# A change to a kernel

A Trainium2 kernel in raw Bass. Each change is traced through the code before it is run; then its result is given, and at the end why.

## The inputs

From the reference program:

~~~python
D_MODEL = 1024
BATCH = 1
SEQ = 128
DEPTH = 2
DEC_BATCH = 1
DEC_SEQ = 512
PAST_LEN = 128
GRID_W = 64
HEAD_DIM = 64
N_BRANCH = 4
BRANCH_DIM = D_MODEL // N_BRANCH
NA_HEADS = BRANCH_DIM // HEAD_DIM
NA_WIN_H = 8
NA_WIN_W = 16
NA_QCOLS = 16
NA_KCOLS = 32
SWA_Q_HEADS = BRANCH_DIM // HEAD_DIM
SWA_KV_HEADS = 2
SWA_WINDOW = 128
SWA_BLOCK = 128
FNET_GROUPS = 4
FNET_GROUP_DIM = BRANCH_DIM // FNET_GROUPS
DIFF_HEADS = 4
DIFF_V_DIM = BRANCH_DIM // DIFF_HEADS
DIFF_QK_DIM = DIFF_V_DIM // 2
D_FF = ((-(-8 * D_MODEL // 3)) + 255) // 256 * 256
Q_BLOCK = 128
ROPE_BASE = 10000.0
NORM_EPS = 1e-6
NEG_INF = -1e30
NA_W = NA_HEADS * HEAD_DIM
SWA_QW = SWA_Q_HEADS * HEAD_DIM
SWA_KW = SWA_KV_HEADS * HEAD_DIM
FNET_W = FNET_GROUPS * FNET_GROUP_DIM
DIFF_QKW = DIFF_HEADS * 2 * DIFF_QK_DIM
DIFF_VW = DIFF_HEADS * DIFF_V_DIM
SPLIT_SIZES = (NA_W, NA_W, NA_W, SWA_QW, SWA_KW, SWA_KW, FNET_W, DIFF_QKW, DIFF_QKW, DIFF_VW)
kernel_name = "hybrid_flow_prefix_step"
~~~

The reference program's inputs, by name, type and shape:

~~~text
x_prompt: float32 [1, 128, 1024]
x_sample: float32 [1, 512, 1024]
cache_na_kv: float32 [1, 2, 2, 128, 4, 64]
cache_swa_kv: float32 [1, 2, 2, 128, 2, 64]
cache_diff_kv: float32 [1, 2, 2, 128, 4, 64]
c: float32 [1, 1024]
c_ctx: float32 [1024]
norm1_g: float32 [2, 1024]
norm2_g: float32 [2, 1024]
ada_w: float32 [2, 1024, 6144]
ada_b: float32 [2, 6144]
w_in: float32 [2, 1024, 2304]
na_rpb: float32 [2, 4, 15, 31]
swa_sink: float32 [2, 4]
diff_lambda: float32 [2, 4, 32]
diff_subln_g: float32 [2, 64]
w_branch: float32 [2, 4, 256, 1024]
w_gate: float32 [2, 1024, 4096]
b_gate: float32 [2, 4096]
w_o: float32 [2, 1024, 1024]
w_ffn_in: float32 [2, 1024, 5632]
w_ffn_out: float32 [2, 2816, 1024]
final_norm_g: float32 [1024]
~~~

## The kernel

This version passes the check below. Parts that the changes do not touch are left out, as marked.

~~~python
from contextlib import ExitStack
import math
import numpy as np
import concourse.bass as bass
from concourse import mybir
F32 = mybir.dt.float32
F32R = mybir.dt.float32r
ALU = mybir.AluOpType
ACT = mybir.ActivationFunctionType
AX = mybir.AxisListType
P = 128
DM = 1024
KD = DM // P
NCTX, NLAT = 128, 512
T = NCTX + NLAT
TH = T // 2
TILES = T // P
L = 2
DFF = 2816
HD = 64
GRID_W = 64
PAST = 128
KEYS = NLAT + PAST
# ... lines 24 to 26 left out
SC_DIFF = 32 ** -0.5
NA_Q, SWA_Q, DIFF_Q, NA_K, DIFF_K, SWA_K = 0, 2, 4, 6, 8, 10
IN_A, IN_B = 10, 8
QK = IN_A + 1
V_NA, V_SWA, V_DIFF = 0, 256, 384
NBR = 4
FA, FB = 12, 10
N_GATE = KD * NBR
# ... lines 35 to 41 left out
W_IN, GATE, W_O, FF_A, OUT_A, FF_B, OUT_B = range(7)
ADA_A, ADA_B = 0, 48
AG_E, AG_L = 2, 4
# ... lines 45 to 53 left out
NP = len(PAIRS)
F_OF = [sum(1 if k == "df" else 2 for k, _, _ in PAIRS[:p]) for p in range(NP + 1)]
NF = F_OF[NP]
BRANCH_ORDER = (2, 0, 1, 3)
STEPS = KD + 2
TURN_NA, TURN_SWA, TURN_DF = 11, 21, NP
def step_order():
    first = NBR * KD - KD
# ... lines 62 to 65 left out
def fill_plan():
    order, at, fill = step_order(), 0, {}
    def take(p, place, n):
        nonlocal at
        fill[p, place] = order[at:at + n]
        at += n
    take(0, "f", 1)
    take(0, "a", KD - 1)
    take(0, "z", 2)
    for p in range(1, NP):
        kind, t, _ = PAIRS[p]
        take(p, "a", 1)
        if p in (TURN_NA, TURN_SWA):
            take(p, "x", 2)
# ... lines 80 to 88 stand in the diff
def gates_in(p, place):
# ... lines 90 to 95 stand in the diff
    b, kd = BRANCH_ORDER[n // KD], n % KD
    return b, kd, NBR * kd + b
def span_of(kind, t):
    if t is None:
        return 0, 0
# ... lines 101 to 106 left out
def build(nc, xT, ada, adb, win, wgu, wo, wff, wfa, wfb, vec, cond, fgv, cst, rope, dft, bias, ckT, cvt,
          yT, okT, ovt):
    with ExitStack() as ctx:
        def sem(name):
            return ctx.enter_context(nc.semaphore(name))
        def at(off, name, shape, dt=F32):
            return nc.alloc_sbuf_tensor_at(name, shape, dt, offset=off)
# ... lines 114 to 118 left out
        TB = 4 * T
        a_, b_, c_, e_, d_ = room(QK * TB), room(2 * KD * TB), room(TILES * 640 * 4), room(8 * TB), room(KD * TB)
        pts_, ck_ = room(2 * TB), room(5 * PAST * 4)
        prob_, sp_, cv_, bt_ = room(2 * (KEYS + 1) * 4), room(2 * (KEYS + 1) * 4), room(640 * 4), room(2 * KEYS * 4)
        x = at(a_, "x", [P, KD, T])
        rstd, sqacc = at(a_ + KD * TB, "rstd", [P, T]), at(a_ + (KD + 1) * TB, "sqacc", [P, T])
        qk = at(a_, "qk", [P, QK, T])
        H = at(b_, "H", [P, 2, KD, T], F32R)
        adae = at(b_, "adae", [P, 2 * AG_E, 4, KD * P])
        V = at(c_, "V", [P, TILES, 640])
        G = at(c_, "G", [P, 2, FA, T], F32R)
        BR = at(e_, "BR", [P, 2, 4, T], F32R)
        dfs = at(e_, "dfs", [P, 4, 2 * NLAT])
        mg = at(d_, "mg", [P, KD, T])
        xn = mg
        ft, ftp = at(d_, "ft", [P, 2, 2, NLAT]), at(d_ + 16 * NLAT, "ftp", [P, 2, 2, NCTX])
        fs = at(d_, "fs", [P, 2, NS])
        rp = [at(e_ + 2 * TB, "rp0", [P, 2, NLAT]), at(e_ + 6 * TB, "rp1", [P, 2, NLAT])]
        pts, ck = at(pts_, "pts", [P, 2, KEYS]), at(ck_, "ck", [P, 5, PAST])
# ... lines 138 to 144 stand in the diff
        tmp = at(room(4 * TB), "tmp", [P, 4, T])
        wst = at(room(2 * FA * P * 4), "wst", [P, 2, FA * P])
        wr = at(room(4 * FA * P * 4), "wr", [P, 2, 2, FA * P], F32R)
        con = at(room(NCC * 4), "con", [P, NCC])
        cds = at(room(KD * 32 * 4), "cds", [P, KD, 32])
# ... lines 150 to 160 left out
        ssq, srt = st[:, 20:40], st[:, 40:60]
        sel = st[:, 80:82]
        xs = nc.dram_tensor("xs", (P, KD, T), F32, kind="Internal").ap()
        lp = [ctx.enter_context(nc.psum_tensor(f"lp{i}", [P, 2, 512], F32)) for i in range(2)]
        ss = [ctx.enter_context(nc.psum_tensor(f"ss{i}", [P, 2, 512], F32)) for i in range(2)]
# ... lines 166 to 171 left out
        ld_a = [sem(f"ld_a{i}") for i in range(2 * AG_E)]
        ld_m, ld_m2, ada_round = sem("ld_m"), sem("ld_m2"), sem("ada_round")
# ... lines 174 to 182 left out
        split = sem("split")
        a_hi = sem("a_hi")
# ... lines 185 to 188 left out
        v_f = sem("v_f")
# ... lines 190 to 204 left out
        sub_a, sub_s, sub_d = sem("sub_a"), sem("sub_s"), sem("sub_d")
# ... lines 206 to 210 left out
        PER_VF = 1 + KD // 2 + KD
        S_H1, S_MG, S_H2, S_GA, S_GB = range(5)
        HI0, PER_HI = {S_MG: 0, S_GA: KD, S_GB: KD + FA}, KD + FA + FB
# ... lines 214 to 221 left out
        def behind(l, stage, j, s):
            last = SLOTS[stage] // 2 - 1
            if not isinstance(j, int) or j < last:
                return l, stage, j + 1, s
            return (l, stage + 1, 0, s) if stage < OUT_B else (l + 1, W_IN, 0, s) if l + 1 < L else None
        ident, ones = con[:, C_ID:C_ID + P], con[:, C_ONE:C_ONE + P]
        class Own:
            def __init__(self, eng, s):
                self.eng, self.s, self.n = eng, s, 0
            def mark(self, ins):
                self.n += 1
                ins.then_inc(self.s, 1)
            def wait(self):
                self.eng.wait_ge(self.s, self.n)
# ... lines 236 to 243 stand in the diff
            i = c // 4 - 1
            return groups_in(l)[i] if c % 4 == 0 and 0 <= i < len(groups_in(l)) else None
        def rounds_late(l):
            return 2 * AG_E + l * ROUNDS
        def rounds_next(l):
            return rounds_late(l) + 2 * AG_L
# ... lines 250 to 252 left out
        def _(sy):
# ... lines 254 to 259 left out
            def weight(l, stage, src, j, s, skip=0):
                n = l * PER_SLOT + SLOT0[stage] // 2 + j
                sy.wait_ge(w_lo[s], 1 + n)
                sy.dma_start(wst[:, s, 0:UNITS[stage] * P], src[l, 2 * j + s + skip]).then_inc(ld_w[s], 16)
# ... lines 264 to 267 left out
            def quad(l, first, r, n):
                sy.wait_ge(ada_round, n)
                sy.dma_start(sm[:], adb[l, bass.ds(first + 4 * r, 4)].rearrange("c p k -> p c k")).then_inc(ld_m, 16)
# ... lines 271 to 283 left out
            for i in range(2 * AG_E):
# ... lines 285 to 287 left out
                sy.dma_start(adae[:, i], adb[0, 4 * i:4 * i + 4].rearrange("c p k -> p c k")).then_inc(ld_a[i], 16)
            for l in range(L):
                for c in range(2, IN_A + IN_B):
                    weight(l, W_IN, win, c // 2, c % 2)
                    i = (c - 3) // 2
                    if c % 2 and c >= 3 and i < 2 * len(groups_in(l)):
                        rnd = 2 * groups_in(l)[0] + i
# ... lines 295 to 301 left out
                sy.wait_ge(ada_round, rounds_late(l) + 2 * AG_L - 2)
# ... lines 303 to 323 left out
                    sy.wait_ge(st_x, 16 * KD * l)
                for k in range(KD):
                    if ahead + k < N_GATE:
                        job_weight(l, ahead + k)
                    sy.dma_start(x[:, k, :], (xs if l else xT)[:, k, :]).then_inc(ld_x, 16)
# ... lines 329 to 336 stand in the diff
                if l + 1 < L:
                    for s in range(2):
                        weight(l, FF_A, wff, 0, s)
                    sy.wait_ge(drained[0], 1 + l * PER_DR + D0[W_O])
                    for r in range(2 * AG_E):
# ... lines 342 to 351 left out
                for stage, src in ((OUT_A, wfa), (FF_B, wff), (OUT_B, wfb)):
                    j0 = 0
                    if stage == OUT_B and l + 1 < L:
# ... lines 355 to 359 left out
                        for t, ready, rnd in ((sm, ld_m, 0), (smh, ld_m2, 1)):
                            sy.dma_start(t[:], adb[l + 1, 8 * AG_E + 4 * rnd:8 * AG_E + 4 * rnd + 4].rearrange("c p k -> p c k"))\
                                .then_inc(ready, 16)
# ... lines 363 to 365 left out
                    if stage == OUT_A and l + 1 < L:
                        sy.wait_ge(mod_out, AG_L * (l + 1))
# ... lines 368 to 383 left out
        def _(pe):
            def product(out, w, act, k, first, last):
                for i, (wi, ai) in enumerate(((0, 0), (0, 1), (1, 0))):
                    for h in range(2):
                        mm = pe.matmul(out[:, h, 0:TH], w[wi], act[:, ai, k, h * TH:(h + 1) * TH],
                                       start=first and i == 0, stop=last and i == 2)
                return mm
            def weight_unit(s, n):
                return [wr[:, s, i, n * P:(n + 1) * P] for i in range(2)]
            def chunk(l, stage, j, s, act, kk, ready=None, halfway=None):
                pe.wait_ge(drained[s], 1 + l * PER_DR + D0[stage] + j)
                for n, k in enumerate(kk):
                    if halfway is not None and n == len(kk) // 2:
# ... lines 397 to 403 stand in the diff
                    weights(l, stage, 0, s)
                    pe.wait_ge(drained[s], 1 + l * PER_DR + D0[stage])
                both = 5
                for k, s in [(k, s) for k in range(both) for s in range(2)] + [(k, s) for s in range(2) for k in range(both, KD)]:
                    if s == 0:
                        pe.wait_ge(split, l * PER_SPL + SP0[ready] + k + 1)
                    mm = product(lp[s], weight_unit(s, k), H, k, k == 0, k == KD - 1)
                    if k == KD - 1:
                        mm.then_inc(lin[s], 1)
            def weights(l, stage, j, s):
                pe.wait_ge(w_lo[s], 1 + l * PER_SLOT + SLOT0[stage] // 2 + j + 1)
            def fill(l, p, place):
                for n, k in FILL.get((p, place), ()):
                    s = n % 2
                    if k < KD:
# ... lines 419 to 421 left out
                        mm = product(lp[0], weight_unit(s, k), H, k, k == 0, k == KD - 1)
                        if k == KD - 1:
                            mm.then_inc(lin[0], 1)
                    else:
# ... lines 426 to 428 left out
                        mm = product(lp[1], weight_unit(s, k), BR, 2 * (n // KD % 2) + k - KD, k == KD, k == STEPS - 1)
                        if k == STEPS - 1:
                            mm.then_inc(lin[1], 1)
            def modulate(rows, units, q):
# ... lines 433 to 439 stand in the diff
                for c in range(KD):
                    mm = pe.matmul(sflat[1][:, col + 2 * c:col + 2 * c + 2], grow[:, c * P:(c + 1) * P], sel,
                                   start=True, stop=True)
                mm.then_inc(group_turned, 1)
            def norm_sum(n):
                pe.wait_ge(ld_c, 16)
                pe.wait_ge(sqs, n)
                for t in range(TILES):
                    mm = pe.matmul(ss[0][:, 0, t:t + 1], sqacc[:, t * P:(t + 1) * P], ones[:, 0:1], start=True, stop=True)
                mm.then_inc(nsum, 1)
            def norm_spread(n):
                for t in range(TILES):
                    pe.wait_ge(diag, n * TILES + t + 1)
                    mm = pe.matmul(sflat[0][:, t * P:(t + 1) * P], ones, rstd[:, t * P:(t + 1) * P], start=True, stop=True)
                mm.then_inc(nbc, 1)
# ... lines 455 to 461 left out
            def scores(l, p):
# ... lines 463 to 465 left out
                else:
                    pe.wait_ge(pt_out, l * NF + F_OF[p])
# ... lines 468 to 480 left out
                if p:
                    pe.wait_ge(o_out, l * NF + F_OF[p])
# ... lines 483 to 487 left out
            def turn_probs(l, p):
                kind, t, c = PAIRS[p]
                _, n = span_of(kind, t)
                for u in range(F_OF[p + 1] - F_OF[p]):
# ... lines 492 to 495 left out
                    for j in range(4 - n, 5):
                        mm = pe.transpose(sflat[u][:, j * P:(j + 1) * P], prob[:, u, j * P:(j + 1) * P], ident)
                    mm.then_inc(t_done, 1)
            def values(l, p):
                kind, t, c = PAIRS[p]
                lo, n = span_of(kind, t)
                for u in range(F_OF[p + 1] - F_OF[p]):
                    f = F_OF[p] + u
                    pe.wait_ge(pt_out, l * NF + f + 1)
                    if l * NF + f >= 2:
                        pe.wait_ge(o_out, l * NF + f - 1)
                    if t is not None:
                        pe.wait_ge(ld_cv, 16 * (l + 1))
                    v0 = {"na": V_NA + (2 * c + u) * HD, "swa": V_SWA + u * HD, "df": V_DIFF + c * HD}[kind]
                    for j in range(4 - n, 5):
                        val = V[:, 0, v0:v0 + HD] if t is None else \
                            cv[:, v0:v0 + HD] if j == 4 else V[:, 1 + lo + j - (4 - n), v0:v0 + HD]
                        mm = pe.matmul(sflat[f % 2][:, KEYS:KEYS + HD], pts[:, f % 2, j * P:(j + 1) * P], val,
                                       start=(j == 4 - n), stop=(j == 4))
                    mm.then_inc(pv_done, 1)
            def turn_branch(l, p):
                for c in range(2):
                    for t in range(TILES):
# ... lines 519 to 526 stand in the diff
                if l == 0:
# ... lines 528 to 534 stand in the diff
                            turn_group(1, MODS_EARLY)
                    turn_group(2, MODS_EARLY + 2 * KD)
# ... lines 537 to 546 stand in the diff
                    s = c % 2
                    g = turn_at(l, c)
                    def turn_late():
                        if AG_L * l + g:
                            pe.wait_ge(mod_out, AG_L * l + g)
# ... lines 552 to 554 left out
                    if c == 0:
                        first_pair(l, W_IN, S_H1)
                    elif c > 1:
                        weights(l, W_IN, c // 2, s)
                        chunk(l, W_IN, c // 2, s, H, range(KD), halfway=turn_late if g is not None else None)
                    if c > IN_A:
                        j, b = c - 1 - IN_A, (c - 1) % 2
                        pe.wait_ge(drained[b], 1 + l * PER_DR + (c - 1) // 2 + 1)
                        if l * NV_TM + j:
                            pe.wait_ge(v_out, l * NV_TM + j)
                        pe.wait_ge(mod_out, AG_L * l + AG_L - (1 if c >= 4 * len(groups_in(l)) else 2))
                        for t in range(TILES):
                            mm = pe.transpose(sflat[1][:, t * P:(t + 1) * P], tmp[:, 2 + b, t * P:(t + 1) * P], ident)
# ... lines 568 to 574 stand in the diff
                    pe.wait_ge(v_out, l * NV_TM + NV_TM - 1 + c)
                    for kc in range(4):
                        for i in range(2):
                            pe.matmul(ss[c][:, i, 0:NS], FU[:, 1 + kc, c * P:(c + 1) * P],
                                      dfs[:, kc, i * NLAT:i * NLAT + NS], start=(kc == 0), stop=(kc == 3))
                    for i in range(2):
                        mm = pe.matmul(ss[c][:, i, NLAT - P:NLAT], FU[:, 0, c * P:(c + 1) * P],
                                       con[:, C_C1 + i * P:C_C1 + (i + 1) * P], start=True, stop=True)
                    mm.then_inc(f1, 1)
# ... lines 584 to 591 left out
                for c in range(2):
                    for i in range(2):
                        mm = pe.matmul(ss[0][:, c, NLAT - P:NLAT], con[:, C_CB + i * P:C_CB + (i + 1) * P], ftp[:, c, i, :],
                                       start=(i == 0), stop=(i == 1))
                mm.then_inc(f3, 1)
                for p in range(NP + 1):
# ... lines 598 to 600 left out
                    if 1 <= p <= len(TURNS):
                        pe.wait_ge(pt_out, l * NF + F_OF[p - 1] + 1)
# ... lines 603 to 605 left out
                    if p in (TURN_NA, TURN_SWA):
                        pe.wait_ge(pt_out, l * NF + F_OF[p])
# ... lines 608 to 612 left out
                    fill(l, p, "b")
                    if p < NP:
                        scores(l, p)
                    fill(l, p, "z")
                pe.wait_ge(sub_d, l + 1)
# ... lines 618 to 633 stand in the diff
                        for r in range(2 * AG_E):
                            if r == 0:
                                first_pair(l, ff, S_H2)
                            with pe.Fori(max(3 * r, 1), 3 * r + 3) as j:
                                for s in range(2):
                                    weights(l, ff, j, s)
                                    chunk(l, ff, j, s, H, range(KD))
                            if r == 0:
                                turn_group(late + AG_L, MODS_LATE + 2 * KD * (AG_L - 1))
# ... lines 643 to 649 stand in the diff
                            with pe.Fori(1, 3) as j:
                                for s in range(2):
                                    weights(l, ff, j, s)
                                    chunk(l, ff, j, s, H, range(KD))
                            turn_group(late + AG_L, MODS_LATE + 2 * KD * (AG_L - 1))
                        with pe.Fori(3 if ff == FF_A else 0, SLOTS[ff] // 2) as j:
                            for s in range(2):
                                weights(l, ff, j, s)
                                chunk(l, ff, j, s, H, range(KD))
                    if ff == FF_B and l + 1 < L:
                        pe.wait_ge(mod_out, AG_L * (l + 1))
                        turn_group(rounds_next(l) // 2 + AG_E, MODS_EARLY + 2 * KD * (AG_E - 1))
# ... lines 662 to 668 left out
        def _(act):
            own = Own(act, a_own)
            def root(n):
                act.wait_ge(nsum, n)
                act.activation(rt, ss[0][:, 0, 0:TILES], ACT.Sqrt, bias=epst, scale=1.0 / DM).then_inc(nrt, 1)
            def weight_hi(at):
                if at is None:
                    return
                l, stage, j, s = at
# ... lines 678 to 682 left out
                elif stage == W_O and isinstance(j, int) and j == 0:
                    act.wait_ge(lin[1], gate0(l) + N_GATE - 1 + s)
                else:
                    act.wait_ge(lin[s], 1 + l * PER_DR + D0[stage] + j)
                act.activation(wr[:, s, 0, 0:w], wst[:, s, 0:w], ACT.Copy).then_inc(w_hi[s], 1)
            def jobs_hi(l, jobs):
                for n in jobs:
                    weight_hi(behind(l, GATE, n // 2, n % 2))
            def h_hi_part(l, k):
                if k % 2 == 0:
                    act.wait_ge(norm_x, l * 2 * KD + k + 1)
                    act.activation(xn[:, k, 0:NCTX], xn[:, k, 0:NCTX], ACT.Identity, bias=mod[:, k, 0:1],
                                   scale=am[:, 0, k, 0:1])
                    own.step(act.activation(xn[:, k, NCTX:T], xn[:, k, NCTX:T], ACT.Identity,
                                            bias=mod[:, k, 1:2], scale=am[:, 0, k, 1:2]))
                else:
                    act.wait_ge(v_f, odd_h(l, k))
                act.activation(H[:, 0, k, :], xn[:, k, :], ACT.Copy).then_inc(h_hi, 1)
            def gate_tanh(l, jobs):
                for n in jobs:
# ... lines 703 to 705 left out
                    act.activation(halves(tmp[:, 2 + n % 2, :]), lp[0][:, :, 0:TH], ACT.Tanh,
                                   bias=vc[:, i:i + 1], scale=0.5).then_inc(drained[0], 1)
            def exps(l, p):
# ... lines 709 to 711 left out
                for u in range(2):
                    g = 2 * (l * NP + p) + u
                    act.wait_ge(s_pre, g + 1)
                    if p:
                        act.wait_ge(t_done, l * NF + min(F_OF[p - 1] + u + 1, F_OF[p]))
# ... lines 717 to 723 left out
                    act.activation(prob[:, u, lo:hi], src, ACT.Exp, bias=nm[:, q:q + 1],
                                   scale=SC_DIFF if kind == "df" else 1.0, accum_out=rs[:, q:q + 1]).then_inc(s_exp, 1)
# ... lines 726 to 734 left out
            def branch_hi(l, i, gain=1.0):
                for c in range(2):
                    act.wait_ge(bt_done, l * 6 + 2 * (i - 1) + c + 1)
                    act.activation(BR[:, 0, 2 * (i % 2) + c, :], sflat[c][:, 0:T], ACT.Copy, scale=gain).then_inc(br_hi, 1)
# ... lines 739 to 747 left out
            for k in range(KD):
                if k >= 2:
                    act.wait_ge(sqs, k - 1)
                act.activation(tmp[:, 2 + k % 2, :], x[:, k, :], ACT.Square).then_inc(sq, 1)
            def grow_copy(rows, n):
# ... lines 753 to 755 left out
                act.activation(grow[:], rows[:, :, :].rearrange("p a b -> p (a b)"), ACT.Copy).then_inc(grow_out, 1)
            for l in range(L):
# ... lines 758 to 763 left out
                act.activation(rstd[:], sflat[0][:, 0:T], ACT.Copy).then_inc(nrs, 1)
# ... lines 765 to 777 left out
                for c in range(IN_A + IN_B):
                    s = c % 2
                    act.wait_ge(lin[s], 1 + l * PER_DR + c // 2 + 1)
                    if c < IN_A or c == IN_A + NV_TM:
                        to = qk[:, c if c < IN_A else SWA_K, :]
                    else:
                        to = tmp[:, 2 + s, :]
# ... lines 785 to 791 left out
                act.wait_ge(v_f, l * PER_VF + KD // 2 + 1)
# ... lines 793 to 796 left out
                act.activation(ft[:, 0, :, 0:NS], ss[0][:, :, 0:NS], ACT.Copy)
                act.activation(ftp[:, 0, :, :], ss[0][:, :, NLAT - P:NLAT], ACT.Copy).then_inc(f2, 1)
                act.wait_ge(f3, l + 1)
                for c in range(2):
                    act.activation(fs[:, c, :], ss[1][:, c, 0:NS], ACT.Copy, scale=(NLAT * HD) ** -0.5).then_inc(f_sin, 1)
                for c in range(2):
                    act.wait_ge(f4, 2 * l + c + 1)
                    act.activation(BR[:, 0, c, :], tmp[:, c, :], ACT.Copy).then_inc(br_hi, 1)
                for p in range(NP + 1):
                    if p:
                        probs_out(l, p - 1)
                    gate_tanh(l, gates_in(p, "a"))
# ... lines 809 to 836 stand in the diff
                        act.wait_ge(sqs, sq0 + 2 * j + s - 1)
                        act.activation(tmp[:, 2 + s, :], x[:, 2 * j + s, :], ACT.Square).then_inc(sq, 1)
                        weight_hi(behind(l, stage, j, s))
                root_table()
                with act.Fori(0, KD // 2 - 1) as j:
                    squares(W_O, j, l * 2 * KD + KD)
                squares(W_O, KD // 2 - 1, l * 2 * KD + KD)
# ... lines 844 to 852 left out
                for ff, out, n, f0, sg in ((FF_A, OUT_A, FA, 0, S_GA), (FF_B, OUT_B, FB, FA, S_GB)):
                    def hidden(i, s):
                        act.wait_ge(lin[0], 1 + l * PER_DR + D0[ff] + i + 1)
                        act.activation(halves(tmp[:, 2 + s, :]), lp[0][:, :, 0:TH], ACT.Silu).then_inc(drained[0], 1)
# ... lines 857 to 859 left out
                        act.activation(G[:, 0, i, :] if isinstance(i, int) else G[:, 0, bass.ds(i, 1), :]
                                       .rearrange("p a t -> p (a t)"), tmp[:, s, :], ACT.Copy).then_inc(a_hi, 1)
# ... lines 862 to 886 left out
        def _(ve):
            own = Own(ve, v_own)
            def rstd_of(n):
                ve.wait_ge(nrt, n)
                own.step(ve.reciprocal(rt, rt))
                for t in range(TILES):
                    ve.tensor_scalar(rstd[:, t * P:(t + 1) * P], ident, rt[:, t:t + 1], None, ALU.mult).then_inc(diag, 1)
                ve.wait_ge(nbc, n)
            def sum_square(n, k2):
                ve.wait_ge(sq, n)
                ve.tensor_tensor(sqacc[:], sqacc[:], tmp[:, 2 + k2, :], ALU.add).then_inc(sqs, 1)
                ve.wait_ge(sqs, n)
            def normalised(k, over_rms):
                ve.tensor_tensor(xn[:, k, :], x[:, k, :], over_rms, ALU.mult).then_inc(norm_x, 1)
            def odd(l, k):
# ... lines 902 to 905 left out
                m.then_inc(v_f, 1)
            def weight_lo(at):
                if at is None:
                    return
                l, stage, j, s = at
# ... lines 911 to 914 left out
            def jobs_lo(l, jobs):
                for n in jobs:
                    weight_lo(behind(l, GATE, n // 2, n % 2))
# ... lines 918 to 944 left out
            def merge(l, jobs):
                for n in jobs:
                    b, kd, _ = job(n)
                    ve.wait_ge(lin[1], gate0(l) + n + 1)
                    ve.wait_ge(drained[0], gate0(l) + n + 1)
                    gate, up = halves(tmp[:, 2 + n % 2, :]), lp[1][:, :, 0:TH]
                    first, last = n < KD, n >= (NBR - 1) * KD
                    if not first:
                        own.wait()
                    if last and kd:
                        ve.wait_ge(v_f, l * PER_VF + 1 + KD // 2 + kd)
                    ve.scalar_tensor_tensor(out=halves(mg[:, kd, :] if first else tmp[:, 1, :]), in0=gate, scalar=1.0, in1=up,
                                            op0=ALU.add, op1=ALU.mult).then_inc(drained[1], 1)
                    if not first:
                        ve.wait_ge(drained[1], gate0(l) + n + 1)
                        m = ve.tensor_tensor(mg[:, kd, :], mg[:, kd, :], tmp[:, 1, :], ALU.add)
                        if last:
                            m.then_inc(v_f, 1)
                        else:
                            own.mark(m)
            def maxima(l, p):
# ... lines 966 to 968 left out
                for u in range(2):
# ... lines 970 to 981 left out
                    elif kind == "swa" or (kind == "na" and n):
# ... lines 983 to 991 left out
                        ve.tensor_scalar(mx, mx, -1.0, None, ALU.mult).then_inc(s_pre, 1)
                    else:
                        own.step(ve.tensor_reduce(mx, S[:, lo:KEYS], AX.X, ALU.max))
                        ve.tensor_scalar(mx, mx, -(1.0 if kind == "na" else SC_DIFF), None, ALU.mult).then_inc(s_pre, 1)
            def rotate(l, n):
                ve.wait_ge(rot, l * len(TURNS) + n + 1)
                ve.tensor_tensor(tmp[:, 0, 0:NLAT], ss[0][:, 0, :], rp[n >= 3][:, 1, :], ALU.mult).then_inc(rot_read, 1)
            def rotated(l, n):
# ... lines 1000 to 1002 left out
                ve.tensor_tensor(qk[:, c, NCTX:T], tmp[:, 0, 0:NLAT], tmp[:, 1, 0:NLAT], ALU.add).then_inc(roped, 1)
                ve.wait_ge(roped, l * len(TURNS) + n + 1)
            def sums(l, p):
# ... lines 1006 to 1011 left out
                if kind == "df":
                    own.step(ve.scalar_tensor_tensor(out=c1[:, 0:1], in0=rs[:, q:q + 1], scalar=neglam,
                                                     in1=rv[:, q8 + 1:q8 + 2], op0=ALU.mult, op1=ALU.mult))
                    ve.scalar_tensor_tensor(out=prob[:, 0, lo:KEYS], in0=prob[:, 1, lo:KEYS], scalar=c1[:, 0:1],
                                            in1=prob[:, 0, lo:KEYS], op0=ALU.mult, op1=ALU.add).then_inc(s_comb, 1)
            def outputs(l, p):
                kind, t, c = PAIRS[p]
                g = 2 * (l * NP + p)
                for u in range(F_OF[p + 1] - F_OF[p]):
                    f = F_OF[p] + u
                    h = {"na": 2 * c + u, "swa": c + 2 * u, "df": c}[kind]
                    tile = 0 if t is None else 1 + t
                    to = otm[:, tile, h * HD:(h + 1) * HD]
                    q8 = (g + u) % 8
                    ve.wait_ge(pv_done, l * NF + f + 1)
                    ve.tensor_scalar(to, sflat[f % 2][:, KEYS:KEYS + HD], rv[:, q8:q8 + 1], None, ALU.mult).then_inc(o_out, 1)
# ... lines 1028 to 1035 stand in the diff
                    hi, lo = BR[:, 0, 2 * (i % 2) + c, :].bitcast(F32), BR[:, 1, 2 * (i % 2) + c, :]
                    if gain is None:
                        m = ve.tensor_tensor(lo, sflat[c][:, 0:T], hi, ALU.subtract)
                    else:
                        m = ve.scalar_tensor_tensor(out=lo, in0=sflat[c][:, 0:T], scalar=gain, in1=hi,
                                                    op0=ALU.mult, op1=ALU.subtract)
                    m.then_inc(br_lo, 1)
            def early(l):
                ve.wait_ge(ld_v, 16 * (l + 1))
                modulation(0, KD * AG_E, AG_E + l * (AG_E + AG_L), MODS_EARLY)
# ... lines 1046 to 1053 left out
            for l in range(L):
                ve.wait_ge(ld_v, 16 * (l + 1))
                ah = l * PER_HI
# ... lines 1057 to 1072 left out
                for c in range(IN_A + IN_B):
                    g = turn_at(l, c)
                    if g is not None:
                        modulation(KD * (AG_E + g), KD, late + g + 1, MODS_LATE + 2 * KD * g, mod_out)
                        if g == 2:
                            ve.wait_ge(mod_out, AG_L * l + g + 1)
                            gains(1, 32, V_N2, 2 * l + 2)
                    if c > IN_A:
                        j = c - 1 - IN_A
                        ve.wait_ge(turned, l * NV_TM + j + 1)
                        to = V[:, :, j * P:(j + 1) * P] if j < 5 else FU[:, :, (j - 5) * P:(j - 4) * P]
                        ve.tensor_copy(to, sflat[1][:, 0:T].rearrange("p (t c) -> p t c", t=TILES)).then_inc(v_out, 1)
# ... lines 1085 to 1089 left out
                m.then_inc(v_f, 1)
# ... lines 1091 to 1095 left out
                ve.tensor_copy(ftp[:, 1, :, :], ss[1][:, :, NLAT - P:NLAT]).then_inc(f2, 1)
                ve.wait_ge(f3, l + 1)
                for c in range(2):
                    ve.tensor_scalar(tmp[:, c, 0:NCTX], ss[0][:, c, NLAT - P:NLAT], (NCTX * HD) ** -0.5, None, ALU.mult)
                    ve.wait_ge(f_sin, 2 * l + c + 1)
                    ve.scalar_tensor_tensor(out=tmp[:, c, NCTX:NCTX + NS], in0=ss[0][:, c, 0:NS], scalar=(NLAT * HD) ** -0.5,
                                            in1=fs[:, c, :], op0=ALU.mult, op1=ALU.add)
                    ve.scalar_tensor_tensor(out=tmp[:, c, NCTX + NS:T], in0=ss[0][:, c, NS - 2:0:-1], scalar=(NLAT * HD) ** -0.5,
                                            in1=fs[:, c, NS - 2:0:-1], op0=ALU.mult, op1=ALU.subtract).then_inc(f4, 1)
                for c in range(2):
                    ve.wait_ge(br_hi, l * PER_BR + c + 1)
                    ve.tensor_tensor(BR[:, 1, c, :], tmp[:, c, :], BR[:, 0, c, :].bitcast(F32), ALU.subtract).then_inc(br_lo, 1)
                for p in range(NP + 1):
                    if p in (TURN_NA, TURN_SWA):
                        branch_lo(l, 1 if p == TURN_NA else 2)
                    if 1 <= p <= len(TURNS):
                        if p == 1:
                            ve.wait_ge(ld_r, 32 * (l + 1))
# ... lines 1114 to 1149 stand in the diff
                        residual(l, stage, j, s, gate)
                        if sq0 is not None:
                            sum_square(sq0 + 2 * j + s + 1, s)
                        weight_lo(behind(l, stage, j, s))
                with ve.Fori(0, KD // 2 - 1) as j:
                    outer(W_O, j, 16, l * 2 * KD + KD)
                outer(W_O, KD // 2 - 1, 16, l * 2 * KD + KD)
                rstd_of(2 * l + 2)
                for k in range(KD + 2):
# ... lines 1159 to 1165 left out
                    if k == KD + 1:
                        own.wait()
                    if k >= 2:
# ... lines 1169 to 1173 left out
                        m.then_inc(split, 1)
                for ff, out, n, f0, sg in ((FF_A, OUT_A, FA, 0, S_GA), (FF_B, OUT_B, FB, FA, S_GB)):
                    def hidden(i, s):
# ... lines 1177 to 1183 left out
                        ve.wait_ge(a_hi, ah + HI0[sg] + i + 1)
                        g = [G[:, h, i, :] if isinstance(i, int) else G[:, h, bass.ds(i, 1), :].rearrange("p a t -> p (a t)")
                             for h in range(2)]
                        ve.tensor_tensor(g[1], tmp[:, s, :], g[0].bitcast(F32), ALU.subtract).then_inc(split, 1)
# ... lines 1188 to 1192 left out
                    if ff == FF_A:
                        g = AG_L - 1
                        modulation(KD * (AG_E + g), KD, late + AG_L + (l + 1 < L), MODS_LATE + 2 * KD * g, mod_out)
                        ve.wait_ge(mod_out, AG_L * (l + 1))
# ... lines 1197 to 1204 left out
            for k in range(KD):
                ve.scalar_tensor_tensor(out=x[:, k, :], in0=x[:, k, :], scalar=fg[:, k:k + 1], in1=sflat[0][:, 0:T],
                                        op0=ALU.mult, op1=ALU.mult).then_inc(fin, 1)
# ... lines 1208 to 1252 left out
def kernel(**inputs):
    import concourse.bacc as _bacc
    from concourse.bass_utils import run_bass_kernel_spmd as _run
    I = {k: np.asarray(v) for k, v in inputs.items()}
# ... lines 1257 to 1262 left out
    adb = I["ada_w"][:, :, ADA_A * P:].reshape(L, KD, P, ADA_B // KD, DM).transpose(0, 3, 1, 2, 4)
# ... lines 1264 to 1297 left out
    for n, shape in (("yT", (P, KD, T)), ("okT", (L, P, 5, NCTX)), ("ovt", (L, NCTX, 640))):
        args.append(nc.dram_tensor(n, shape, F32, kind="ExternalOutput").ap())
# ... lines 1300 to 1308 left out
~~~

## The check

Each version is built for the chip and then run in the instruction-level simulator with its race detector on. The run must end, and the outputs must be finite and agree with the reference within bounds. A version can fail by a data race, a semaphore race, a deadlock, NaN or inf, wrong values, a read of memory that it has not written, or a refusal by the build. The simulator fills memory that was never written with NaN and refuses most reads of bytes that still belong to an earlier tile.

## Change 1, to the kernel above

~~~diff
--- before.py
+++ after.py
@@ -80,9 +80,9 @@
         take(p, "b", 1)
         take(p, "z", 2 if t is None else {"na": 4, "swa": 3, "df": 5}[kind])
     left = order.index((N_GATE - KD, KD)) - at
-    take(NP, "a", 3)
-    take(NP, "z", (left - 3) // 2)
-    take(NP, "x", left - 3 - (left - 3) // 2)
+    take(NP, "a", 1)
+    take(NP, "z", left - 1 - KD)
+    take(NP, "x", KD)
     take(NP + 1, "a", len(order) - at)
     return fill
 FILL = fill_plan()
@@ -90,6 +90,8 @@
     return [n for n, k in FILL.get((p, place), ()) if k == KD - 1]
 def ups_in(p, place):
     return [n for n, k in FILL.get((p, place), ()) if k == STEPS - 1]
+def ups_of(p):
+    return [n for place in "axbz" for n in ups_in(p, place)]
 def starts_in(p):
     return [n for place in "faxbz" for n, k in FILL.get((p, place), ()) if k == 0]
 def job(n):
@@ -138,7 +140,7 @@
         prob, sp = at(prob_, "prob", [P, 2, KEYS + 1]), at(sp_, "sp", [P, 2, KEYS + 1])
         cv, bt = at(cv_, "cv", [P, 640]), at(bt_, "bt", [P, 2, KEYS])
         sm = at(prob_, "sm", [P, 4, KD * P])
-        smc, smh = at(c_, "smc", [P, 4, KD * P]), at(b_, "smh", [P, 4, KD * P])
+        smc, smc3, smh = at(c_, "smc", [P, 3, KD * P]), at(pts_, "smc3", [P, 1, KD * P]), at(b_, "smh", [P, 4, KD * P])
         o_ = room(TILES * 256 * 4)
         otm, FU = at(o_, "otm", [P, TILES, 256]), at(o_, "FU", [P, TILES, 256])
         grow = at(room(KD * P * 4), "grow", [P, KD * P])
@@ -236,8 +238,9 @@
             def step(self, ins):
                 self.mark(ins)
                 self.wait()
-        def next_places(p):
-            return [n for q in ((p - 1, "b"), (p - 1, "z"), (p, "a"), (p, "x")) for n in ups_in(*q)]
+        M_BR = 2
+        def merged(i, k):
+            return BR[:, i, k, :] if k < M_BR else H[:, i, k, :]
         def turn_at(l, c):
             if l and c == 2:
                 return 0
@@ -329,8 +332,9 @@
                 for s in range(2):
                     weight(l, W_O, wo, 0, s)
                 sy.wait_ge(lin[1], gate0(l) + N_GATE)
-                for t, ready, rnd in ((sm, ld_m, 2 * AG_L - 2), (smc, ld_m2, 2 * AG_L - 1)):
-                    sy.dma_start(t[:], adb[l, 8 * AG_E + 4 * rnd:8 * AG_E + 4 * rnd + 4].rearrange("c p k -> p c k")).then_inc(ready, 16)
+                for t, ready, first in ((sm, ld_m, 0), (smc, ld_m2, 4), (smc3, ld_m2, 7)):
+                    n, first = t.shape[1], 8 * (AG_E + AG_L - 1) + first
+                    sy.dma_start(t[:], adb[l, first:first + n].rearrange("c p k -> p c k")).then_inc(ready, 16)
                 with sy.Fori(1, SLOTS[W_O] // 2) as j:
                     for s in range(2):
                         weight(l, W_O, wo, j, s)
@@ -397,7 +401,7 @@
                         halfway()
                     if ready is not None:
                         pe.wait_ge(split, l * PER_SPL + SP0[ready] + n + 1)
-                    mm = product(lp[s], weight_unit(s, n), act, k, n == 0, n == len(kk) - 1)
+                    mm = product(lp[s], weight_unit(s, n), BR if stage == W_O and k < M_BR else act, k, n == 0, n == len(kk) - 1)
                 mm.then_inc(lin[s], 1)
             def first_pair(l, stage, ready):
                 for s in range(2):
@@ -433,7 +437,7 @@
                 for h in range(2):
                     for j in range(4):
                         mm = pe.matmul(rows[32 * j:32 * j + 32, h, :], cds[:, 4 * q + j, :],
-                                       units[:, j, h * 512:(h + 1) * 512], start=(q == 0), stop=(q == 1))
+                                       units[j][:, h * 512:(h + 1) * 512], start=(q == 0), stop=(q == 1))
                 mm.then_inc(ada_round, 1)
             def turn_group(n, col):
                 pe.wait_ge(grow_out, n)
@@ -519,8 +523,10 @@
                         mm = pe.transpose(sflat[c][:, t * P:(t + 1) * P], otm[:, t, c * P:(c + 1) * P], ident)
                     mm.then_inc(bt_done, 1)
             quads = [0, 0]
-            def quad_in(i):
-                quads[i] += 1
+            def four(t):
+                return [t[:, j, :] for j in range(4)]
+            def quad_in(i, parts=1):
+                quads[i] += parts
                 pe.wait_ge((ld_m, ld_m2)[i], 16 * quads[i])
             pe.wait_ge(cond_wide, 1)
             for l in range(L):
@@ -528,7 +534,7 @@
                     for g in range(AG_E):
                         for q in range(2):
                             pe.wait_ge(ld_a[2 * g + q], 16)
-                            modulate(lp[g], adae[:, 2 * g + q], q)
+                            modulate(lp[g], four(adae[:, 2 * g + q]), q)
                         if g == 0:
                             norm_sum(KD)
                             norm_spread(0)
@@ -537,10 +543,10 @@
                 else:
                     pe.wait_ge(mods, 2 * l + 1)
                     quad_in(0)
-                    modulate(ss[1], sm, 0)
+                    modulate(ss[1], four(sm), 0)
                     norm_sum(l * 2 * KD + KD)
                     quad_in(1)
-                    modulate(ss[1], smh, 1)
+                    modulate(ss[1], four(smh), 1)
                     norm_spread(2 * l)
                 late = AG_E + l * (AG_E + AG_L)
                 for c in range(IN_A + IN_B):
@@ -568,7 +574,7 @@
                         mm.then_inc(turned, 1)
                     if c % 2 and c < 4 * len(groups_in(l)):
                         quad_in(0)
-                        modulate(ss[0], sm, c // 2 % 2)
+                        modulate(ss[0], four(sm), c // 2 % 2)
                 pe.wait_ge(mod_out, AG_L * (l + 1) - 1)
                 pe.wait_ge(ld_d, 16 * (l + 1))
                 for c in range(2):
@@ -618,16 +624,18 @@
                 turn_branch(l, NP)
                 fill(l, NP, "x")
                 fill(l, NP + 1, "a")
-                first_pair(l, W_O, S_MG)
+                for s in range(2):
+                    weights(l, W_O, 0, s)
+                    chunk(l, W_O, 0, s, H, range(KD), ready=None if s else S_MG)
                 with pe.Fori(1, KD // 2) as j:
                     for s in range(2):
                         weights(l, W_O, j, s)
                         chunk(l, W_O, j, s, H, range(KD))
                 quad_in(0)
-                modulate(ss[1], sm, 0)
+                modulate(ss[1], four(sm), 0)
                 norm_sum(l * 2 * KD + 2 * KD)
-                quad_in(1)
-                modulate(ss[1], smc, 1)
+                quad_in(1, 2)
+                modulate(ss[1], [smc[:, 0, :], smc[:, 1, :], smc[:, 2, :], smc3[:, 0, :]], 1)
                 norm_spread(2 * l + 1)
                 for ff, out, inner in ((FF_A, OUT_A, S_GA), (FF_B, OUT_B, S_GB)):
                     if ff == FF_A and l + 1 < L:
@@ -643,7 +651,7 @@
                             if r % 2 == 0 and r:
                                 turn_group(rounds_next(l) // 2 + r // 2, MODS_EARLY + 2 * KD * (r // 2 - 1))
                             quad_in(0)
-                            modulate(ss[0], sm, r % 2)
+                            modulate(ss[0], four(sm), r % 2)
                     else:
                         if ff == FF_A:
                             first_pair(l, ff, S_H2)
@@ -809,28 +817,32 @@
                     if p in (TURN_NA, TURN_SWA):
                         branch_hi(l, 1 if p == TURN_NA else 2)
                         gate_tanh(l, gates_in(p, "x"))
-                    if p < NP:
-                        jobs_hi(l, next_places(p))
                     gate_tanh(l, gates_in(p, "b"))
                     if p < NP:
+                        for place in "axb":
+                            jobs_hi(l, ups_in(p, place))
                         exps(l, p)
                         gate_tanh(l, gates_in(p, "z"))
+                        jobs_hi(l, ups_in(p, "z"))
                 act.wait_ge(sub_a, l + 1)
                 act.activation(srt, ssq, ACT.Sqrt, bias=epst, scale=1.0 / HD).then_inc(sub_s, 1)
-                jobs_hi(l, ups_in(NP - 1, "b") + ups_in(NP - 1, "z") + ups_in(NP, "a"))
                 gate_tanh(l, gates_in(NP, "z"))
-                jobs_hi(l, ups_in(NP, "z"))
                 branch_hi(l, 3, vc[:, V_SUBG:V_SUBG + 1])
                 gate_tanh(l, gates_in(NP, "x"))
-                jobs_hi(l, ups_in(NP, "x"))
+                def merged_hi(kk):
+                    for k in kk:
+                        act.wait_ge(v_f, l * PER_VF + 1 + KD // 2 + k + 1)
+                        act.activation(merged(0, k), mg[:, k, :], ACT.Copy, scale=0.5).then_inc(a_hi, 1)
                 for n, k in FILL[NP + 1, "a"]:
                     if k == KD - 1:
                         gate_tanh(l, [n])
+                        if n == N_GATE - 1:
+                            merged_hi(range(M_BR, M_BR + 2))
                     if k == STEPS - 1:
                         jobs_hi(l, [n])
-                for k in range(KD):
-                    act.wait_ge(v_f, l * PER_VF + 1 + KD // 2 + k + 1)
-                    act.activation(H[:, 0, k, :], mg[:, k, :], ACT.Copy, scale=0.5).then_inc(a_hi, 1)
+                        if n == N_GATE - 4:
+                            merged_hi(range(M_BR))
+                merged_hi(range(M_BR + 2, KD))
                 def squares(stage, j, sq0):
                     for s in range(2):
                         act.wait_ge(drained[s], 1 + l * PER_DR + D0[stage] + j + 1)
@@ -1028,8 +1040,12 @@
                     if kind == "df":
                         i = tile * 4 + h
                         ve.wait_ge(o_out, l * NF + f + 1)
-                        own.step(ve.tensor_tensor_reduce(out=tmp[:, 0, 0:HD], in0=to, in1=to, scale=1.0, scalar=0.0,
-                                                         op0=ALU.mult, op1=ALU.add, accum_out=ssq[:, i:i + 1]))
+                        m = ve.tensor_tensor_reduce(out=tmp[:, 0, 0:HD], in0=to, in1=to, scale=1.0, scalar=0.0,
+                                                    op0=ALU.mult, op1=ALU.add, accum_out=ssq[:, i:i + 1])
+                        if f == NF - 1:
+                            m.then_inc(sub_a, 1)
+                        else:
+                            own.step(m)
             def branch_lo(l, i, gain=None):
                 for c in range(2):
                     ve.wait_ge(br_hi, l * PER_BR + 2 * i + c + 1)
@@ -1114,36 +1130,39 @@
                         rotate(l, p - 1)
                     if p:
                         outputs(l, p - 1)
+                    if 1 <= p < NP:
+                        merge(l, ups_of(p - 1))
                     if p < NP:
                         maxima(l, p)
                     if 1 <= p <= len(TURNS):
                         rotated(l, p - 1)
-                    for place in ((p - 1, "z"), (p, "a"), (p, "x"), (p, "b")):
-                        if place != (NP, "x"):
-                            merge(l, ups_in(*place))
                     if p < NP:
                         sums(l, p)
-                        jobs_lo(l, next_places(p))
-                ve.memset(sqacc[:], 0.0).then_inc(sub_a, 1)
+                        jobs_lo(l, ups_of(p))
                 ve.wait_ge(sub_s, l + 1)
                 own.step(ve.reciprocal(ssq, srt))
                 own.step(ve.tensor_scalar(srt, ssq, vc[:, V_LI + 1:V_LI + 2], None, ALU.mult))
                 df = otm[:, :, :].rearrange("p t (h d) -> p t h d", h=4)
                 ve.tensor_tensor(df, df, srt.rearrange("p (t h o) -> p t h o", t=TILES, o=1).to_broadcast([P, TILES, 4, HD]),
                                  ALU.mult).then_inc(sub_d, 1)
-                jobs_lo(l, ups_in(NP - 1, "b") + ups_in(NP - 1, "z") + ups_in(NP, "a"))
-                merge(l, ups_in(NP, "z"))
-                jobs_lo(l, ups_in(NP, "z"))
+                own.mark(ve.memset(sqacc[:], 0.0))
+                merge(l, ups_of(NP - 1))
                 branch_lo(l, 3, vc[:, V_SUBG:V_SUBG + 1])
-                merge(l, ups_in(NP, "x"))
-                jobs_lo(l, ups_in(NP, "x"))
+                def merged_lo(kk):
+                    for k in kk:
+                        ve.wait_ge(a_hi, ah + HI0[S_MG] + k + 1)
+                        ve.scalar_tensor_tensor(out=merged(1, k), in0=mg[:, k, :], scalar=0.5, in1=merged(0, k).bitcast(F32),
+                                                op0=ALU.mult, op1=ALU.subtract).then_inc(split, 1)
                 for n in ups_in(NP + 1, "a"):
+                    if n == N_GATE - 1:
+                        merged_lo(range(M_BR, M_BR + 2))
                     merge(l, [n])
-                    jobs_lo(l, [n])
-                for k in range(KD):
-                    ve.wait_ge(a_hi, ah + HI0[S_MG] + k + 1)
-                    ve.scalar_tensor_tensor(out=H[:, 1, k, :], in0=mg[:, k, :], scalar=0.5, in1=H[:, 0, k, :].bitcast(F32),
-                                            op0=ALU.mult, op1=ALU.subtract).then_inc(split, 1)
+                    if n < N_GATE - 1:
+                        jobs_lo(l, [n])
+                    if n == N_GATE - 4:
+                        merged_lo(range(M_BR))
+                merged_lo(range(M_BR + 2, KD))
+                jobs_lo(l, [N_GATE - 1])
                 ve.wait_ge(ld_x, 16 + 16 * KD * (l + 1))
                 def outer(stage, j, gate, sq0):
                     for s in range(2):
~~~

### Trace

1. The diff, in order.
- `fill_plan`: place NP gets "a" 1, "z" left-1-KD and "x" KD steps.
- `ups_of` is added.
- `smc` shrinks to 3 units at `c_`, and `smc3` is 1 unit at `pts_`.
- `next_places` gives way to `M_BR`/`merged`: merged slices 0 and 1 live in BR.
- The sync queue makes three loads, two of them on `ld_m2`.
- `chunk` takes BR for W_O with k < 2. `modulate` takes a list of units, and `quad_in` takes parts.
- W_O no longer starts with `first_pair`.
- ACT: weight jobs move, and `merged_hi` is split in three.
- - DVE: `sub_a` moves onto the last reduce, the merges of ups in "a", "x" and "b" move one pair later, `merged_lo` is split, and the `sqacc` memset moves.

2. Space of `smc`. `c_` is `TILES*640*4` = 12800 bytes. Three units are 3*4096 = 12288 and fit. The old 16384 ran 3584 bytes into `e_`, which is BR[0,0], now live through W_O. `smc3` is 4096 bytes in `pts_` (2*2560 = 5120). Both loads follow `lin[1] >= gate0+N_GATE`, after the last `values` reads of V, cv and pts on PE. G spans 61440 bytes from `c_`, covering both. It is written only in the FF stage, after products that PE issues behind `modulate(..., 1)`. No overlap remains.

3. Indices and counts. `8*(AG_E+AG_L-1)` = 40, so the firsts are 40, 44 and 47 with sizes 4, 3 and 1. The old rounds gave 40 and 44. Is the shared `ld_m2` a race? Layer 0 adds 32 and PE waits for 32, the sum of both. In layer 1 `smh` brings 48, waited for at 48. Then two more bring 80, waited for at 80. The Trainium skill's DMA page warns of a partial wait while two DMAs share a semaphore, but each wait here is for the full total, so different increments cannot meet it.

4. `modulate` operands. `four(t)` gives `[P, KD*P]` slices, and `units[j][:, h*512:(h+1)*512]` is 512 columns. The list for the last round holds smc 0, 1, 2 and smc3 0, which are units 44 to 47. Same product as before.

5. Are there ups in place NP that no one merges? DVE now merges `ups_of(p-1)` for p below NP, then `ups_of(NP-1)`, then (NP+1,"a"). `step_order`'s body is left out. The two weight slots `s = n % 2` admit at most gates 24 and 25 before (24,8), so 26*8+24*2 = 256 steps can precede it. PAIRS is also out; with 10 na, 10 swa and 20 df pairs, `at` is about 240 to 242 and `left` 14 to 16. If the last 16 steps are gates 24 and 25, as the exact `KD` for "x" fits, up 23 ends at step 239, in (39,"z"). Place NP then holds no up. An interleaving of up 23 between those gates would break this, but no printed line shows one.

6. Does the later merge block PE? An up ending at step i is followed by the next up's start at i+9 in plain order. A pair has at most 7 steps (1+1+5, or 1+2+1+2 at the turns), pair 0 apart. An up ending in (p,"a") thus has its successor in (p+1,"z") at the earliest. DVE merges it in p+1 after `outputs(l, p)`, which needs `values(p)`, and before `maxima(p+1)`. PE's "z" comes after `scores(p+1)`, and nothing in the merge waits on that z. No cycle.

7. Do the weight jobs block? ACT issues `jobs_hi` for a, x and b before `exps(p)`; PE does those fills before `scores(p)`. For z they come after `exps(p)`. DVE's `jobs_lo(ups_of(p))` follows `sums(p)` and waits on the z fill, which of DVE's work needs only what comes earlier. Job 25's weights follow up 23 at p = 39, before `outputs(39)`. If its sync load waited for something after that, it would hang; the lines 303-323 are left out, and nothing printed shows such a wait.

8. Scratch reuse. `merge` now sits between `rotate`, which fills tmp[:,0], and `rotated`, which reads tmp[:,0] and tmp[:,1]. For n < KD the merge writes `mg[:, kd]` directly and does not touch tmp[:,1]. The rotations end at about p = 6 (`TURNS` is left out), where about 4 jobs are done. The second operand's write is in left-out lines of `rotated`, after the merge. `outputs` writes tmp[:,0,0:HD] only for df pairs. Clean as far as printed.

9. `sub_a`. The increment sits on the reduce with `f == NF - 1`, once a layer. Earlier reduces were waited for by `own.step`, so ACT's read of `ssq` is ordered after all of them. DVE overwrites `ssq` only after `sub_s`. The memset is marked on `own`, and `merge(l, ups_of(NP - 1))` with job 23 calls `own.wait()`. Later merges wait as well, so `sum_square` sees zeros. The region is qk slot 9: the last scores were finished before the last `pv_done`.

10. BR 0 and 1 as merged home. Final ups use `2 * (n // KD % 2)` = 2, so they read BR 2 and 3. Ups 16 to 23 used BR 0 and 1; the merges of 24 and 25 wait on `lin[1]` beyond them, and `merged_hi` waits on their `v_f`. ACT writes half 0, DVE waits on `a_hi` for half 1. Both writes are ordered behind PE's reads.

11. H slices 2 and 3. `merged_hi(range(2, 4))` follows `gate_tanh(l, [31])`, whose input is the finished gate 31, the last H reader. It waits for `v_f` of merges 26 and 27. Is the order 0,1 first? Gate 31 needs slot 1 free from up 29, so `jobs_hi` of 28 and slices 0 and 1 come earlier. `a_hi` therefore counts 1 to 8 in k order. DVE does `merged_lo` 0,1 after merge 28, and 2,3 before merge 31. ACT can reach both without merge 31.

12. W_O start. PE's s = 0 chunk waits for `split` up to 8. Its weights come from `jobs_lo(30)`. The s = 1 weights come from `jobs_lo(l, [N_GATE - 1])` after all eight splits. ACT's `jobs_hi(31)` waits only on `ld_w[1]` and `lin[1] >= gate0+32`. The chunk itself waits on `drained[s]`, and s = 1 inherits the split order on PE. In the Fori, k is a Python value, so the BR choice holds in each trip.

13. Weighing. The riskiest new access is W_O's read of BR 0 and 1, closed by `v_f`, `a_hi` and `split`, with the shortened `smc` clearing its bytes. The open points are the hidden step order and the hidden sync waits of steps 5 and 7; either would show as a hang. The printed lines show no fault, so the forecast is a pass.

Verdict before the run: it passes the check (chance of passing: 77 in 100).

### Result

The version passed the check. It also gave the right result on a Trainium2 chip.

## Why change 1 passed

A near version failed with a data race:

~~~text
RaceCondition: Single-core race (core 0)
WRITE(smc_72) without proper synchronization with prior op READ(BR_57) which is PE instruction #3619, but this WRITE is only synchronized with PE instructions through #3614. The current op is SDMA packets on HWDGE queue of SP (qSPDynamicHW) engines 0,1,2,3,4,5,6,7,8,9,10,11,12,13,14,15 (#110 on engine 0).
Prior Instruction I-5005 :  PE Matmult out=[dt.float32@lp0_set:[[1024, 128], [1, 320]]] in=[dt.float32r@BR_57_set:[[5120, 128], [1, 320]], dt.float32r@wr_79_set+1536:[[6144, 128], [1, 128]]] start_tensor_calc=False stop_tensor_calc=False tile_size=(128, 128) tile_position=(0, 0) 
[cut]
~~~

From that version to this one (the hunks that bear on the fault; 4 others are left out):

~~~diff
--- before.py
+++ after.py
@@ -141,5 +141,5 @@
         cv, bt = at(cv_, "cv", [P, 640]), at(bt_, "bt", [P, 2, KEYS])
         sm = at(prob_, "sm", [P, 4, KD * P])
-        smc, smh = at(c_, "smc", [P, 4, KD * P]), at(b_, "smh", [P, 4, KD * P])
+        smc, smc3, smh = at(c_, "smc", [P, 3, KD * P]), at(pts_, "smc3", [P, 1, KD * P]), at(b_, "smh", [P, 4, KD * P])
         o_ = room(TILES * 256 * 4)
         otm, FU = at(o_, "otm", [P, TILES, 256]), at(o_, "FU", [P, TILES, 256])
@@ -333,6 +333,7 @@
                     weight(l, W_O, wo, 0, s)
                 sy.wait_ge(lin[1], gate0(l) + N_GATE)
-                for t, ready, rnd in ((sm, ld_m, 2 * AG_L - 2), (smc, ld_m2, 2 * AG_L - 1)):
-                    sy.dma_start(t[:], adb[l, 8 * AG_E + 4 * rnd:8 * AG_E + 4 * rnd + 4].rearrange("c p k -> p c k")).then_inc(ready, 16)
+                for t, ready, first in ((sm, ld_m, 0), (smc, ld_m2, 4), (smc3, ld_m2, 7)):
+                    n, first = t.shape[1], 8 * (AG_E + AG_L - 1) + first
+                    sy.dma_start(t[:], adb[l, first:first + n].rearrange("c p k -> p c k")).then_inc(ready, 16)
                 with sy.Fori(1, SLOTS[W_O] // 2) as j:
                     for s in range(2):
@@ -437,5 +438,5 @@
                     for j in range(4):
                         mm = pe.matmul(rows[32 * j:32 * j + 32, h, :], cds[:, 4 * q + j, :],
-                                       units[:, j, h * 512:(h + 1) * 512], start=(q == 0), stop=(q == 1))
+                                       units[j][:, h * 512:(h + 1) * 512], start=(q == 0), stop=(q == 1))
                 mm.then_inc(ada_round, 1)
             def turn_group(n, col):
@@ -523,6 +524,8 @@
                     mm.then_inc(bt_done, 1)
             quads = [0, 0]
-            def quad_in(i):
-                quads[i] += 1
+            def four(t):
+                return [t[:, j, :] for j in range(4)]
+            def quad_in(i, parts=1):
+                quads[i] += parts
                 pe.wait_ge((ld_m, ld_m2)[i], 16 * quads[i])
             pe.wait_ge(cond_wide, 1)
@@ -630,8 +633,8 @@
                         chunk(l, W_O, j, s, H, range(KD))
                 quad_in(0)
-                modulate(ss[1], sm, 0)
+                modulate(ss[1], four(sm), 0)
                 norm_sum(l * 2 * KD + 2 * KD)
-                quad_in(1)
-                modulate(ss[1], smc, 1)
+                quad_in(1, 2)
+                modulate(ss[1], [smc[:, 0, :], smc[:, 1, :], smc[:, 2, :], smc3[:, 0, :]], 1)
                 norm_spread(2 * l + 1)
                 for ff, out, inner in ((FF_A, OUT_A, S_GA), (FF_B, OUT_B, S_GB)):
~~~

The easiest place to break was the shared memory behind `c_`. `merged(i, k)` now keeps merged slices 0 and 1 in BR, and `chunk` reads them for W_O. The `smc` load waits only for `lin[1] >= gate0(l) + N_GATE`, so nothing orders it with W_O's reads.

`c_` has 640*5*4 = 12800 bytes. The near version's four units take 16384 and run 3584 bytes into `e_`: all 2560 bytes of `BR[:, 0, 0, :]` and 1024 bytes of `BR[:, 0, 1, :]`. Its message names that pair: WRITE(smc_72) against a READ of BR_57 at offset 0 by PE #3619, ordered only through #3614. The operand `wr+1536` is the low half of slot 0, unit 0. With the first half of the columns, that is the fifth matmul of the first W_O product, so #3614 is likely the last up matmul, the one that raises `lin[1]`.

In this version `smc` has three units (12288 bytes, inside `c_`) and `smc3` takes 4096 of the 5120 bytes of `pts_`, whose last readers precede that wait. In the passing kernel before the change the overlap existed too, but W_O read H and BR was dead after the last up. The deciding rule comes from the message and the offsets in the code: a write needs an order with every earlier read of the same bytes.

The trace in hindsight. The forecast was right. Step 2 decided it: it found the 3584-byte overlap and both new homes. Its words "which is BR[0,0]" are false: that slice holds 2560 bytes, and 1024 more lie in `BR[:, 0, 1, :]`.

PAIRS and the neighbouring PE lines are left out.

Steps 5, 6, 7 and 8 rested on left-out lines or guessed counts. The result settles the doubts about a hang in steps 5 and 7.

To carry over. When a change keeps a buffer live into a later stage, add up in bytes every tensor placed at a neighbouring offset, and check that any overrun into it is ordered with the new reads.
